# A change to a kernel

A Trainium2 kernel in raw Bass. Each change is traced through the code before it is run; then its result is given, and at the end why.

## The inputs

From the reference program:

~~~python
D_MODEL = 1024
BATCH = 1
SEQ = 256
DEPTH = 2
GRID_W = 64
CTX_LEN = 256
HEAD_DIM = 64
BLOCK = 128
WINDOW = 128
ROPE_BASE = 10000.0
NORM_EPS = 1e-6
NEG_INF = -1e30
N_BRANCH = 4
BRANCH_WIDTH = 256
RW_HEADS = 4
RW_WIDTH = RW_HEADS * HEAD_DIM
RW_DECAY_LORA = 64
RW_AAA_LORA = 64
RW_MV_LORA = 32
RW_GATE_LORA = 128
RW_GN_EPS = 64e-5
SW_HEADS = 4
SW_KV_HEADS = 2
MLA_HEADS = 4
MLA_NOPE = 64
MLA_ROPE = 32
MLA_V = 64
MLA_Q_RANK = 256
MLA_KV_RANK = 128
GA_HEADS = 4
GA_KV_HEADS = 2
D_FF = 3584
N_EXPERTS = 8
TOP_K = 2
D_FF_EXPERT = 3584
MOE_BLOCK = 128
IN_WIDTHS = (4 * RW_WIDTH,
             SW_HEADS * HEAD_DIM, SW_KV_HEADS * HEAD_DIM, SW_KV_HEADS * HEAD_DIM,
             MLA_Q_RANK, MLA_KV_RANK, MLA_ROPE,
             GA_HEADS * HEAD_DIM, GA_KV_HEADS * HEAD_DIM, GA_KV_HEADS * HEAD_DIM,
             N_BRANCH * D_MODEL)
kernel_name = 'hybrid_flow_backbone'
~~~

The reference program's inputs, by name, type and shape:

~~~text
x: float32 [1, 256, 1024]
c: float32 [1, 1024]
ctx: float32 [1, 256, 1024]
c_ctx: float32 [1024]
w_mod: float32 [2, 1024, 6144]
b_mod: float32 [2, 6144]
norm1: float32 [2, 1024]
norm2: float32 [2, 1024]
w_in: float32 [2, 1024, 6560]
w_branch: float32 [2, 4, 256, 1024]
w_out: float32 [2, 1024, 1024]
rw_mu: float32 [2, 2, 1024]
rw_w0: float32 [2, 2, 256]
rw_w1: float32 [2, 2, 256, 64]
rw_w2: float32 [2, 2, 64, 256]
rw_a0: float32 [2, 2, 256]
rw_a1: float32 [2, 2, 256, 64]
rw_a2: float32 [2, 2, 64, 256]
rw_v0: float32 [1, 256]
rw_v1: float32 [1, 256, 32]
rw_v2: float32 [1, 32, 256]
rw_g1: float32 [2, 256, 128]
rw_g2: float32 [2, 128, 256]
rw_k_k: float32 [2, 256]
rw_k_a: float32 [2, 256]
rw_r_k: float32 [2, 256]
rw_ln_w: float32 [2, 256]
rw_ln_b: float32 [2, 256]
sw_sink: float32 [2, 4]
mla_q_norm: float32 [2, 256]
mla_w_uq: float32 [2, 256, 384]
mla_kv_norm: float32 [2, 128]
mla_w_ukv: float32 [2, 128, 512]
ga_q_norm: float32 [2, 64]
ga_k_norm: float32 [2, 64]
ffn_w1: float32 [1, 1024, 3584]
ffn_w3: float32 [1, 1024, 3584]
ffn_w2: float32 [1, 3584, 1024]
moe_router: float32 [1, 1024, 8]
moe_w1: float32 [1, 8, 1024, 3584]
moe_w3: float32 [1, 8, 1024, 3584]
moe_w2: float32 [1, 8, 3584, 1024]
final_norm: float32 [1024]
~~~

## The kernel

This version passes the check below. Parts that the changes do not touch are left out, as marked.

~~~python
import numpy as np
import concourse.bass as bass
from concourse import mybir
from contextlib import ExitStack
P = 128
D = 1024
KD = D // P
CTX = 256
LAT = 256
TOK = CTX + LAT
DEPTH = 2
UW = 2048
UC = UW // KD
RING = 4
MOE_RING = 7
HALF = UW // 2
CH = 128
NCH = TOK // CH
HD = 64
EXPERTS = 8
FF = 3584
FT = FF // P
PAIRS = FF // UC
SLOTS = 128
# ... lines 25 to 31 stand in the diff
PASSES = EXPERTS + AGAIN
MOD_UNITS = 6 * D // UC
NEG = -1e30
F32 = mybir.dt.float32
I32 = mybir.dt.int32
F32R = mybir.dt.float32r
VEC = {}
_n = 0
for _name, _w in (("c", 8), ("cc", 8), ("b_mod", 96), ("norm1", 16), ("norm2", 16), ("final", 8), ("mu", 32),
                  ("w0", 8), ("a0", 8), ("v0", 2), ("k_k", 4), ("k_a", 4), ("r_k", 4), ("ln_w", 4), ("ln_b", 4),
                  ("mla_q", 4), ("mla_kv", 2), ("ga_q", 2), ("ga_k", 2), ("sink", 8), ("eps", 1), ("eps_kk", 1),
                  ("eps_gn", 1)):
    VEC[_name] = _n
    _n += _w
NVEC = _n
SM = {}
_n = 0
for _name, _w in (("w1", 256), ("a1", 256), ("g1", 256), ("v1", 64), ("w2", 256), ("a2", 256), ("g2", 256),
                  ("v2", 256), ("uq", 768), ("ukv", 512)):
    SM[_name] = _n
    _n += _w
NSM = _n
CN = {}
_n = 0
# ... lines 56 to 62 stand in the diff
FIRST_CN = CN["heads"]
PROJ_UNITS, MERGE_UNITS, OUT_UNITS = 10, 20, 4
MIXER_UNITS = PROJ_UNITS + MERGE_UNITS + OUT_UNITS
FFN_IN_UNITS, FFN_OUT_UNITS = 2 * PAIRS, FT // 2
NORM_MOD_COUNT = 5
EARLY_RING = 4
DENSE_UNITS = EARLY_RING + 2 * (MOD_UNITS - 2 * D // UC) + 2 * D // UC - NORM_MOD_COUNT + 2 * MIXER_UNITS + FFN_IN_UNITS + FFN_OUT_UNITS
EARLY_MODS = 2 * D // UC
EARLY_ORDER = [m for pair in range(EARLY_MODS // 2) for m in (pair, EARLY_MODS // 2 + pair)]
NORM_MODS = ([(1, EARLY_MODS + n) for n in range(3)], [(1, EARLY_MODS + 3 + n) for n in range(2)])
NORM_MOD_TILES = ((0, 4, 16), (30, 34))
assert NORM_MOD_COUNT == sum(len(mods) for mods in NORM_MODS)
ATTENTION_MODS = ([(0, m) for m in range(EARLY_MODS, MOD_UNITS)] + [(1, m) for m in range(EARLY_MODS)],
                  [(1, m) for m in range(EARLY_MODS + NORM_MOD_COUNT, MOD_UNITS)])
ATTENTION_IN = [EARLY_RING + PROJ_UNITS]
ATTENTION_IN.append(ATTENTION_IN[0] + len(ATTENTION_MODS[0]) + MERGE_UNITS + OUT_UNITS + FFN_IN_UNITS + FFN_OUT_UNITS
                    + PROJ_UNITS)
MOD_AT = {(0, m): n for n, m in enumerate(EARLY_ORDER[:EARLY_RING])}
for _at, _mods in zip(ATTENTION_IN, ATTENTION_MODS):
    MOD_AT.update({lm: _at + n for n, lm in enumerate(_mods)})
LAYER_UNITS = tuple([at - PROJ_UNITS + u for u in range(PROJ_UNITS)] + [at + len(mods) + u for u in range(rest)]
                    for at, mods, rest in zip(ATTENTION_IN, ATTENTION_MODS,
                                              (MERGE_UNITS + OUT_UNITS + FFN_IN_UNITS + FFN_OUT_UNITS,
                                               MERGE_UNITS + OUT_UNITS)))
assert LAYER_UNITS[1][-1] == DENSE_UNITS - 1
HALVES = [(u, b) for units in LAYER_UNITS for u in units for b in range(2)]
LAYER_END = (2 * len(LAYER_UNITS[0]), len(HALVES))
LAYER_START = (0, LAYER_END[0])
ATT_AT, GATE_AT = 8, 2 * PROJ_UNITS
OUT_AT = GATE_AT + 2 * MERGE_UNITS
FFN_AT = 2 * MIXER_UNITS
DOWN_AT = FFN_AT + 2 * FFN_IN_UNITS
NORM_MOD_AT = DENSE_UNITS + EXPERTS * MOE_UNITS
EARLY_AT = NORM_MOD_AT + NORM_MOD_COUNT
ALL_UNITS = EARLY_AT + EARLY_MODS - EARLY_RING
assert MOE_UNITS % MOE_RING == 0 and MOE_UNITS % AHEAD == 0 and AHEAD <= MOE_RING
NT = 44
# ... lines 100 to 142 left out
def backbone(nc, wstream, small, vecs, consts, router, xin, out, known):
# ... lines 144 to 146 left out
    with ctx:
# ... lines 148 to 184 left out
        bank = [ctx.enter_context(nc.psum_tensor(f"bank{i}", [P, TOK], F32)) for i in range(8)]
# ... lines 186 to 205 left out
        def C(name, n=128, at=0):
            return cn[:, CN[name] + at:CN[name] + at + n]
        def S(name, at=0, n=128):
# ... lines 209 to 322 left out
        xh = part("tokens_high", [P, KD, SLOTS], tile_at(8))
        xl = part("tokens_low", [P, KD, SLOTS], tile_at(10))
        gh = part("hidden_high", [P, FT, SLOTS], tile_at(14))
        xs = nc.alloc_sbuf_tensor_at("tokens", [P, KD, SMALL], F32, offset=tile_at(8))
        gs = nc.alloc_sbuf_tensor_at("hidden", [P, FT, SMALL], F32, offset=tile_at(14))
        gl = part("hidden_low", [P, FT, SLOTS], hT_at)
        def order_room(name, shape, at, dt=F32):
            return nc.alloc_sbuf_tensor_at(name, shape, dt, offset=hT_at + 4 * (FT * SLOTS + at))
# ... lines 331 to 333 left out
        count8, place8, room8, more8, until8, since8, left8 = (
            order_room(f"{name}8", [P, EXPERTS], 40 + EXPERTS * n)
            for n, name in enumerate(("count", "place", "room", "more", "until", "since", "left")))
        over8 = order_room("over8", [P, EXPERTS, EXPERTS], 96)
        chosen = order_room("chosen", [P, PASSES, EXPERTS], 160)
        chosen_of = order_room("chosen_of", [P, PASSES, EXPERTS], 272)
        halves_of = (T(10)[0:SMALL, :], T(11)[0:SMALL, :])
        gact = T(12).rearrange("p (a f) -> p a f", a=2)
        ghid = T(13).rearrange("p (a f) -> p a f", a=2)
        ys = part("y_rows_high", [P, D], tile_at(21))
        yl = part("y_rows_low", [P, D], tile_at(41))
        slot_gate = rs[:, 0:1]
        pm = T(23).rearrange("p (g t s) -> p g t s", g=2, t=2)
        ptg = part("slot_rows", [P, LAT], tile_at(24))
        past_layers, past_tables = vfirst_at, (cn_at + 4 * CN["sin64"] + 31) // 32 * 32
        gh2 = part("more_hidden", [P, FT, SLOTS], past_layers)
        ptg2 = part("more_slot_rows", [P, LAT], past_layers + 4 * FT * SLOTS)
        ghid2 = nc.alloc_sbuf_tensor_at("more_ghid", [P, UC], F32, offset=past_layers + 4 * (FT * SLOTS + LAT))
        x2 = part("more_tokens", [P, KD, SLOTS], past_tables)
        ys2 = part("more_rows_high", [P, D], past_tables)
        halves2 = nc.alloc_sbuf_tensor_at("more_halves", [P, 2, UW // KD * 2], F32, offset=past_tables + 4 * D)
        yl2 = part("more_rows_low", [P, D], past_tables + 4 * D)
        slot_gate2 = rs[:, 1:2]
        pm2 = T(ROWS).rearrange("p (g t s) -> p g t s", g=2, t=2)
        more_products, more_scalars, more_vectors = sem("more_products"), sem("more_scalars"), sem("more_vectors")
        by_name.update({s.name: s for s in (more_products, more_scalars, more_vectors)})
        e_products, e_scalars, e_vectors = sem("e_products"), sem("e_scalars"), sem("e_vectors")
        moe_used = sem("moe_used")
        half_out, half_added = sem("half_out"), sem("half_added")
        by_name.update({s.name: s for s in (e_products, e_scalars, e_vectors, moe_used)})
        def per_pass(s):
            return MOE_UNITS if s is moe_used else book.known.get(("pass", s.name), 1)
        def in_pass(i, *step):
            name, value = book.known.get(step, ("e_products", 1))
            s = by_name[name]
            return s, (i + 1) * per_pass(s) + value
        BOUNDARY = [(name, b) for name in ("y kept", "gathered kept", "gathered low") for b in range(2)] + \
            [(name, q) for name in ("next high", "next low") for q in range(AHEAD - (name == "next low"))]
# ... lines 372 to 378 stand in the diff
            book.known_next[mark] = book.reached(s)
            for step in BOUNDARY:
                name, value = book.marks.get((kind, *step), (None, 0))
                if name == s.name:
                    assert book.known_next.get(step, (name, value)) == (name, value), (step, kind)
                    book.known_next[step] = (name, value)
        block = ctx.enter_context(nc.Block())
        @block.sync
        def _(sp):
            sp.dma_start(vec[:], vecs).then_inc(vec_loaded, 16)
            for k in (0, KD // 2):
                sp.dma_start(xT[:, k:k + KD // 2, :], xin[:, k:k + KD // 2, :]).then_inc(x_loaded, 16)
            for u in range(RING):
                sp.dma_start(ring[:, u, :], wstream[u]).then_inc(unit_loaded[u], 16)
            scratch = {units[0] + u: l for l, units in enumerate(LAYER_UNITS) for u in (5, 6, 7)}
            assert all(u % RING for u in scratch)
            norm_mods_at = {LAYER_UNITS[0][OUT_AT // 2] + RING: (0, done("branch product", 0, 31)),
                            LAYER_UNITS[0][DOWN_AT // 2] + RING: (1, done("w3", 0, FT - 1))}
            for u in range(RING, DENSE_UNITS):
                if u in norm_mods_at:
                    part_, room_free = norm_mods_at[u]
                    sp.wait_ge(*room_free)
                    for i, t in enumerate(NORM_MOD_TILES[part_]):
                        sp.dma_start(norm_mod_room(t), wstream[NORM_MOD_AT + part_ * len(NORM_MODS[0]) + i])\
                            .then_inc(norm_mods_loaded, 16)
                sp.wait_ge(unit_used, u - RING + 1)
                if u in scratch:
                    sp.wait_ge(*done("hats", scratch[u], 1, 1))
                sp.dma_start(ring[:, u % RING, :], wstream[u]).then_inc(unit_loaded[u % RING], 16)
                if u == RING:
                    for i in range(EARLY_MODS - EARLY_RING):
                        sp.dma_start(early_room(i), wstream[EARLY_AT + i]).then_inc(early_mod_loaded[i], 16)
                if u == RING + 1:
                    sp.dma_start(cn[:, FIRST_CN:NCN], consts[:, FIRST_CN:NCN]).then_inc(const_loaded, 16)
                    sp.dma_start(sm[:], small[0]).then_inc(small_loaded, 16)
                    sp.dma_start(router_w[:], router).then_inc(router_loaded, 16)
            for s in range(MOE_RING):
# ... lines 416 to 455 left out
        def _(pe):
# ... lines 457 to 616 left out
            def kk_sums(l):
# ... lines 618 to 624 left out
                ins.then_inc(*tick(products, "kk sum", l))
# ... lines 626 to 868 left out
            def attention_in(l):
# ... lines 870 to 876 left out
                def head_sum(j):
                    pe.wait_ge(*done("group end", l, 7))
                    mm(bank[4 + j][:, own_cols], C("heads"), T(Y_ + j)[:, own_cols]).then_inc(*tick(products, "y sum", l, j))
# ... lines 880 to 888 left out
                def norm_sum(n):
# ... lines 890 to 896 left out
                    ins.then_inc(*tick(products, "prep sum", l, n))
# ... lines 898 to 1073 left out
            def merge(l):
# ... lines 1075 to 1128 left out
                if l:
                    pe.wait_ge(*done("logit rows kept"))
                    for t in range(2):
                        ins = mm(bank[7][:, t * EXPERTS:(t + 1) * EXPERTS], T(ROWS)[:, t * P:(t + 1) * P], C("sel8", 8))
# ... lines 1133 to 1139 left out
            def dense_ffn(l):
                pe.wait_ge(*done("mod", *NORM_MODS[0][-1]))
                for p in range(PAIRS):
# ... lines 1143 to 1222 left out
            def gather_more():
# ... lines 1224 to 1227 left out
                ins.then_inc(*tick(more_products, "more gathered"))
# ... lines 1229 to 1244 left out
            def expert_pass(i, wide_next=False):
                wide = not is_small(i)
                kind = "wide" if wide else "small"
                slots_next = SLOTS if wide_next else SMALL
                to = slice(0, SLOTS if wide else SMALL)
                full = isinstance(i, int) and i == LARGEST
                def here(*step):
                    return in_pass(i, kind, *step)
                def before(*step):
                    return in_pass(i - 1, *step)
                def hidden_ready(p):
                    return here("hidden low" if wide else "hidden kept", p)
# ... lines 1257 to 1288 left out
                def scatter_last(g):
                    if g < 2:
                        pe.wait_ge(*before("y kept", g))
                        pe.wait_ge(*before("gathered low" if wide else "gathered kept", g))
                    else:
                        pe.wait_ge(*here("added", g - 2))
                    if isinstance(i, int) and i == LARGEST + 1:
                        pe.wait_ge(*done("more y kept", 1))
                    scatter_rows(g, isinstance(i, int) and i == LARGEST + 1).then_inc(*tick(e_products, kind, "scattered", g))
                for p in range(PAIRS):
                    for b in range(2):
                        q = 2 * p + b
                        if q == 0:
                            pe.wait_ge(*before("gathered low" if wide else "gathered kept", 1))
                            if full:
# ... lines 1304 to 1309 left out
                        if wide:
                            by_unit(q, [(bank[3 + p % 2][:], (xh[:, 4 * b + k, :], xl[:, 4 * b + k, :]),
# ... lines 1312 to 1314 left out
                                    [(bank[6 + p % 2][:], x2[:, 4 * b + k, :], slice(k * TOK, (k + 1) * TOK),
                                      b == 0 and k == 0, b == 1 and k == 3) for k in range(4)] if full else (),
                                    () if not full or b else
                                    [done("more half added", p - 2) if p >= 2 else before("y kept", p)])
# ... lines 1319 to 1323 left out
                    if wide and p or p == PAIRS - 1:
                        turn_hidden(p - 1)
                    if full and p:
# ... lines 1327 to 1333 left out
                    if p == 5:
# ... lines 1335 to 1341 left out
                        if full:
                            pe.wait_ge(*done("more gates picked"))
                            pe.wait_ge(*here("added", 3))
                            for t in range(2):
                                mm(bank[1][:, LAT:LAT + 2], pm2[:, 1, t, :], C("ones", 2), t == 0, t == 1)
                            for t in range(2):
                                ins = nc.tensor.transpose(bank[1][:, t * P:(t + 1) * P], pm2[:, 0, t, :], C("ident"))
                            ins.then_inc(*tick(more_products, "more gates turned"))
                pe.wait_ge(*here("tokens picked"))
                for b in range(2):
                    pe.wait_ge(*(here("added", 3) if b else here("gates kept")))
                    if full and b:
                        pe.wait_ge(*done("more gates kept"))
                    gather_tokens(b, slots_next).then_inc(*tick(e_products, kind, "gathered", b))
                if isinstance(i, int) and i + 1 == LARGEST:
                    pe.wait_ge(*done("more tokens picked"))
                    gather_more()
                for q in range(PAIRS):
                    if q == 0:
                        pe.wait_ge(*hidden_ready(PAIRS - 5))
                        if full:
                            pe.wait_ge(*done("more hidden low", PAIRS - 5))
                            pe.wait_ge(*done("more half added", PAIRS - 1))
                    if q >= PAIRS - 4:
                        pe.wait_ge(*hidden_ready(q))
                        if full:
                            pe.wait_ge(*done("more hidden low", q))
                    if not wide:
                        small_unit(2 * PAIRS + q, [(bank[6 + n][rows(c), :], gs[:, 2 * q + c, :],
                                                    slice(c * D + n * 512, c * D + n * 512 + 512), q == 0, q == PAIRS - 1)
                                                   for n in range(2) for c in range(2)])
                    else:
                        by_unit(2 * PAIRS + q,
                                [(bank[6 + n][:], (gh[:, 2 * q + c, :], gl[:, 2 * q + c, :]),
                                  slice(c * D + n * 512, c * D + n * 512 + 512), q == 0 and c == 0, q == PAIRS - 1 and c == 1)
                                 for c in range(2) for n in range(2)],
                                here("low", 2 * PAIRS + q),
                                [(bank[n][:], gh2[:, 2 * q + c, :],
                                  slice(c * D + n * 512, c * D + n * 512 + 512), q == 0 and c == 0, q == PAIRS - 1 and c == 1)
                                 for c in range(2) for n in range(2)] if full else (),
                                [here("gathered low", b) for b in range(2)] if full and q == 0 else ())
                    if q == LAST_TURN:
                        turn_hidden(PAIRS - 1)
                        if full:
                            turn_more(PAIRS - 1)
                pass_end(e_products, kind)
            def final_sums(some):
                for k in some:
                    pe.wait_ge(*done("square", ("final",), k))
                    ins = token_sums(("final",), slice(CTX, TOK), 2, k, k == 0, k == KD - 1)
                if KD - 1 in some:
                    ins.then_inc(*tick(products, "mean square", ("final",)))
            pe.sem_inc(e_products, per_pass(e_products))
            pe.sem_inc(moe_used, MOE_UNITS)
            pe.wait_ge(*done("first picked"))
            for b in range(2):
                for t in range(2):
                    pe.wait_ge(*done("tokens kept", 2 * t + b))
                gather_tokens(b, SMALL).then_inc(*tick(products, "first gathered", b))
            for i in range(BIG_PASSES[-1] + 1):
                expert_pass(i, i + 1 in BIG_PASSES)
            with pe.Fori(BIG_PASSES[-1] + 1, EXPERTS) as i:
                expert_pass(i)
            pe.wait_ge(*done("over again"))
            again = pe.value_load(over_i[0:1, 0:1], min_val=0, max_val=AGAIN)
            with pe.If(again > 0):
                with pe.Fori(0, again) as j:
                    expert_pass(j + EXPERTS)
            for g in range(4):
                if g >= 2:
                    pe.wait_ge(*done("last added", g - 2))
                else:
                    pe.wait_ge(*in_pass(again + (EXPERTS - 1), "y kept", g))
                    pe.wait_ge(*in_pass(again + (EXPERTS - 1), "gathered kept", g))
                scatter_rows(g).then_inc(*tick(products, "last scattered", g))
                if g >= 1:
                    final_sums(range(2 * g - 2, 2 * g))
            final_sums(range(6, 8))
            spread_root(("final",), slice(CTX, TOK), 2)
        @block.scalar
        def _(act):
# ... lines 1423 to 1436 left out
            def squares(tag, cols, after, b=0, first_weights=None, begin=KD):
# ... lines 1438 to 1445 left out
                if tag == ("n2", 1):
                    act.wait_ge(*done("logit rows"))
                    f(T(ROWS)[:, 0:LAT], bank[5][:, 0:LAT], ACT.Copy).then_inc(*tick(scalars, "logit rows kept"))
# ... lines 1449 to 1525 left out
            for l in range(DEPTH):
# ... lines 1527 to 1580 left out
                for i, t in enumerate(IN_ORDER):
# ... lines 1582 to 1594 left out
                    if i == 4:
                        act.wait_ge(*done("kk sum", l))
# ... lines 1597 to 1700 left out
                def norm_root(n):
                    name, tiles, width = norm_jobs[n]
                    ncols = slice(key_only(l, name), TOK)
                    act.wait_ge(*done("prep sum", l, n))
# ... lines 1705 to 1837 left out
            for i in (0, 2, 1, 3):
                act.wait_ge(*done("tokens turned", i))
                f(ftm[:, i // 2, i % 2 * 512:i % 2 * 512 + 512], bank[TURN_BANK[i]][:], ACT.Copy)\
                    .then_inc(*tick(scalars, "tokens kept", i))
            def expert_pass(i, wide_next=False):
                wide = not is_small(i)
                kind = "wide" if wide else "small"
                to = slice(0, SLOTS if wide else SMALL)
                full = isinstance(i, int) and i == LARGEST
                book.again(e_scalars)
                def here(*step):
                    return in_pass(i, kind, *step)
# ... lines 1850 to 1861 left out
                def next_high(q):
                    if not wide_next:
# ... lines 1864 to 1869 left out
                def keep_hidden(p):
                    keep((gh if wide else gs)[:, 2 * p:2 * p + 2, :],
                         bank[5 - 3 * (p % 2)][:, 0:LAT].rearrange("p (k t) -> p k t", k=2)[:, :, to], ("hidden turned", p),
                         "hidden kept", p)
# ... lines 1874 to 1878 left out
                def second_half(p):
# ... lines 1880 to 1882 left out
                    f(halves_of[p % 2], bank[3 + p % 2][SMALL:SLOTS, :], ACT.Copy).then_inc(half_out, 1)
# ... lines 1884 to 1886 left out
                def more_half(p):
                    if p >= 2:
                        act.wait_ge(*done("more hidden", p - 2))
                    f(halves2[0:SMALL, p % 2, :], bank[6 + p % 2][SMALL:SLOTS, :], ACT.Copy)\
# ... lines 1891 to 1895 left out
                def keep_more(p):
                    act.wait_ge(*done("more turned", p))
                    f(gh2[:, 2 * p:2 * p + 2, 0:SMALL],
                      bank[5 - 3 * (p % 2)][:, LAT:TOK].rearrange("p (k t) -> p k t", k=2)[:, :, 0:SMALL], ACT.Copy)\
                        .then_inc(*tick(more_scalars, "more hidden kept", p))
                f(es[:, 2:3], V("eps"), ACT.Silu)
                for p in range(PAIRS):
                    high(2 * p + AHEAD)
                    if wide:
                        gate(p)
                        if full:
# ... lines 1907 to 1914 left out
                    if full:
                        more_gate(p)
                    if full and p:
                        act.wait_ge(*done("more turned", p - 1))
                    if wide and p or p == PAIRS - 1:
                        keep_hidden(p - 1)
                    if full and p:
                        keep_more(p - 1)
                    if p == 5:
                        act.wait_ge(*here("gates turned"))
                        f(slot_gate, bank[0][:, LAT:LAT + 1], ACT.Copy)
                        keep(ptg[:, :], bank[0][:, 0:LAT], ("gates turned",), "gates kept")
                        if full:
                            act.wait_ge(*done("more gates turned"))
                            f(slot_gate2, bank[1][:, LAT:LAT + 1], ACT.Copy)
                            f(ptg2[:, :], bank[1][:, 0:LAT], ACT.Copy).then_inc(*tick(more_scalars, "more gates kept"))
                for b in range(2):
                    slots_next = SLOTS if wide_next else SMALL
                    act.wait_ge(*here("spent", 2 * PAIRS - 1))
                    keep((xh if wide_next else xs)[:, 4 * b:4 * b + 4, :], bank[b][:, 0:4 * slots_next].rearrange("p (k t) -> p k t", k=4), ("gathered", b),
                         "gathered kept", b)
                if isinstance(i, int) and i + 1 == LARGEST:
                    act.wait_ge(*done("more gathered"))
                    f(x2[:, :, 0:SMALL], bank[3][:].rearrange("p (k t) -> p k t", k=KD), ACT.Copy)\
                        .then_inc(*tick(more_scalars, "more tokens kept"))
                for q in range(2 * PAIRS + AHEAD, MOE_UNITS):
                    high(q)
                    if q == 2 * PAIRS + AHEAD + LAST_TURN:
                        if full:
                            act.wait_ge(*done("more turned", PAIRS - 1))
                        keep_hidden(PAIRS - 1)
                        if full:
                            keep_more(PAIRS - 1)
                for q in range(AHEAD):
                    if q == AHEAD - 1:
                        act.wait_ge(*here("gates kept"))
# ... lines 1951 to 1954 left out
                        if full:
# ... lines 1956 to 1959 left out
                act.wait_ge(*(here("next high", AHEAD - 1) if wide_next else here("y high", 1)))
                f(es[:, 3:4], V("eps"), ACT.Copy).then_inc(*tick(e_scalars, kind, "pass left"))
                pass_end(e_scalars, kind)
            for b in range(2):
                act.wait_ge(*done("first gathered", b))
                f(xs[:, 4 * b:4 * b + 4, :], bank[b][:, 0:4 * SMALL].rearrange("p (k t) -> p k t", k=4),
                  ACT.Copy).then_inc(*tick(scalars, "first kept", b))
# ... lines 1967 to 1970 left out
            for i in range(BIG_PASSES[-1] + 1):
                expert_pass(i, i + 1 in BIG_PASSES)
            with act.Fori(BIG_PASSES[-1] + 1, EXPERTS) as i:
# ... lines 1974 to 1981 left out
        def _(dve):
# ... lines 1983 to 1988 left out
            def chain(ins):
                fresh[0] += 1
                ins.then_inc(*tick(vectors, "chain", fresh[0]))
                own()
# ... lines 1993 to 2016 left out
            def pick_largest(n):
                pick = (pick1, pick2)[n]
                chain(vx.reduce_max(top[:, n, :], logit[:], AX.X))
                chain(vx.tensor_tensor(pick[:], logit[:], top[:, n, :].unsqueeze(2).to_broadcast([P, 2, 8]), ALU.is_equal))
# ... lines 2021 to 2025 left out
            def keep_first(n):
                pick = (pick1, pick2)[n]
                chain(vx.scalar_tensor_tensor(pick[:], scan8[:], 1.5, pick[:], ALU.is_lt, ALU.mult))
# ... lines 2029 to 2201 left out
            def running_sums(l, d, j):
                dve.wait_ge(*done("decay", l, d, j))
                w, s = X(d, LW_, j), X(d, Q_, j)
                chain(vx.tensor_scalar(w, w, -float(np.exp(-0.5)), None, ALU.mult))
# ... lines 2206 to 2289 left out
            def mask_blocks(l, n):
# ... lines 2291 to 2301 left out
                step(vx.tensor_tensor(FG_of[n % 2][:, 0], DD[:, 1], mask("eye64"), ALU.add), "F1", l, n)
# ... lines 2303 to 2321 left out
            def solve(l, n):
# ... lines 2323 to 2348 left out
                step(vx.tensor_tensor(FG_of[n % 2][:, 1], DD[:, 0], mask("eye64"), ALU.add), "G1", l, n)
# ... lines 2350 to 2364 left out
            def head_norm(l):
# ... lines 2366 to 2368 left out
                for j in range(2):
                    dve.wait_ge(*done("y sum", l, j))
# ... lines 2371 to 2587 left out
            def pick_more():
                for t in range(2):
                    for at in (0, SMALL):
                        ins = vx.tensor_scalar(pm2[:, 0, t, at:at + SMALL], C("iota", SMALL, SLOTS),
                                               pass_rank[:, t, LARGEST:LARGEST + 1], None, ALU.is_equal)
                return ins
            def pick_more_gates():
                for t in range(2):
                    for at in (0, SMALL):
                        ins = vx.tensor_scalar(pm2[:, 1, t, at:at + SMALL], C("iota", SMALL, SLOTS),
                                               pass_rank[:, t, LARGEST:LARGEST + 1], pass_gate[:, t, LARGEST:LARGEST + 1],
                                               ALU.is_equal, ALU.mult)
                return ins
            def slot_parts(wide):
                return [(slice(0, SLOTS), C("iota", SLOTS))] if wide else \
                    [(slice(a, a + SMALL), C("iota", SMALL)) for a in (0, SMALL)]
            def pick_tokens(e, wide):
                for t in range(2):
                    for at, numbers in slot_parts(wide):
                        ins = vx.tensor_scalar(pm[:, 0, t, at], numbers, pass_rank[:, t, bass.ds(e, 1)], None,
                                               ALU.is_equal)
                return ins
            dve.wait_ge(*done("ranks"))
            chain(vx.tensor_tensor(rank8[:], bank[6][:, 0:16].rearrange("p (t e) -> p t e", t=2), picked[:], ALU.mult))
            chain(vx.tensor_scalar(rank8[:], rank8[:], 1.0, None, ALU.subtract))
            chain(vx.tensor_copy(pass_rank[:, :, 0:1], rank8[:, :, 0:1]))
            step(pick_tokens(0, False), "first picked")
            step(vx.memset(ptg[:, :].bitcast(F32), 0.0), "slot rows cleared")
            own()
            dve.sem_inc(e_vectors, per_pass(e_vectors))
            dve.wait_ge(*done("top exp"))
            chain(vx.tensor_scalar(top[:, 0, :], topd[:], 1.0, None, ALU.add))
            chain(vx.reciprocal(top[:, 0, :], top[:, 0, :]))
            chain(vx.tensor_tensor(top[:, 1, :], topd[:], top[:, 0, :], ALU.mult))
            chain(vx.tensor_tensor(gate8[:], pick1[:], top[:, 0, :].unsqueeze(2).to_broadcast([P, 2, 8]), ALU.mult))
            chain(vx.tensor_tensor(scan8[:], pick2[:], top[:, 1, :].unsqueeze(2).to_broadcast([P, 2, 8]), ALU.mult))
            chain(vx.tensor_tensor(gate8[:], gate8[:], scan8[:], ALU.add))
            chain(vx.tensor_copy(pass_gate[:, :, 0:1], gate8[:, :, 0:1]))
            step(vx.tensor_copy(count8[:], bank[6][:, 16:24]), "counts")
            dve.wait_ge(*done("counts"))
            def by_rows_of(v, n):
                return v.unsqueeze(1).to_broadcast([P, n, EXPERTS])
            def by_columns_of(v, n):
                return v.unsqueeze(2).to_broadcast([P, n, EXPERTS])
            def order_experts():
                vx.memset(over_f[:], 0.0)
                chain(vx.scalar_tensor_tensor(left8[:], count8[:], 8.0, C("lane8", 8), ALU.mult, ALU.subtract))
                chain(vx.tensor_scalar(left8[:, 0:1], left8[:, 0:1], 16.0 * TOK, None, ALU.add))
# ... lines 2636 to 2644 stand in the diff
                for n in (2, 3):
                    chain(vx.scalar_tensor_tensor(more8[:], left8[:], n * SMALL + 0.5, more8[:], ALU.is_gt, ALU.add))
            def turns():
                chain(vx.tensor_tensor_scan(until8[:], C("ones", 8), more8[:], 0.0, ALU.mult, ALU.add))
                chain(vx.tensor_tensor(since8[:], until8[:], more8[:], ALU.subtract))
                chain(vx.tensor_copy(over_f[:, 0:1], until8[:, 7:8]))
                chain(vx.scalar_tensor_tensor(room8[:], since8[:], -float(SMALL), room8[:], ALU.mult, ALU.add))
# ... lines 2652 to 2658 stand in the diff
                chain(vx.tensor_tensor(chosen[:, n:n + m, :], by_rows_of(until8[:], m), by_columns_of(C("iota", m), m),
                                       ALU.is_gt))
                chain(vx.tensor_tensor(chosen_of[:, n:n + m, :], by_rows_of(since8[:], m), by_columns_of(C("iota", m), m),
                                       ALU.is_le))
                chain(vx.tensor_tensor(chosen[:, n:n + m, :], chosen[:, n:n + m, :], chosen_of[:, n:n + m, :], ALU.mult))
            def tables(t, some):
                for table, column in ((rank8, pass_rank), (gate8, pass_gate)):
                    chain(vx.tensor_tensor(chosen_of[:, some, :], chosen[:, some, :],
                                           by_rows_of(table[:, t, :], some.stop - some.start), ALU.mult))
                    chain(vx.reduce_sum(column[:, t, some.start + 1:some.stop + 1], chosen_of[:, some, :], AX.X))
            def shifts():
                n, m = EXPERTS - 1, AGAIN + 1
                chain(vx.tensor_tensor(chosen_of[:, n:n + m, :], chosen[:, n:n + m, :], by_rows_of(room8[:], m), ALU.mult))
                chain(vx.reduce_sum(shift_of[:], chosen_of[:, n:n + m, :], AX.X))
                chain(vx.scalar_tensor_tensor(shift_of[:], C("iota", m), float(SMALL), shift_of[:], ALU.mult, ALU.add))
                for t in range(2):
                    chain(vx.tensor_tensor(pass_rank[:, t, EXPERTS:PASSES + 1], pass_rank[:, t, EXPERTS:PASSES + 1],
                                           shift_of[:], ALU.subtract))
            def experts_of(some):
                chain(vx.tensor_tensor(chosen_of[:, some, :], chosen[:, some, :],
                                       by_rows_of(C("lane8", 8), some.stop - some.start), ALU.mult))
                chain(vx.reduce_sum(over_f[:, some.start + 2:some.stop + 2], chosen_of[:, some, :], AX.X))
            def experts_once():
                experts_of(once)
                step(vx.tensor_copy(over_i[:, 1:EXPERTS + 1], over_f[:, 1:EXPERTS + 1]), "over")
            def experts_again():
                experts_of(further)
                chain(vx.tensor_copy(over_i[:, EXPERTS + 1:PASSES + 2], over_f[:, EXPERTS + 1:PASSES + 2]))
                step(vx.tensor_copy(over_i[:, 0:1], over_f[:, 0:1]), "over again")
            once, further = slice(0, EXPERTS - 1), slice(EXPERTS - 1, PASSES)
            beside = (order_experts, choose, lambda: tables(0, once), lambda: tables(1, once), experts_once)
            beside_full = (rooms, turns, choose_again, lambda: tables(0, further), lambda: tables(1, further), shifts,
                           experts_again)
            def add_rows(g):
                rows_of = acc[:, 2 * g:2 * g + 2, :]
                return vx.tensor_tensor(rows_of, rows_of, bank[g % 2][:].rearrange("p (c t) -> p c t", c=2), ALU.add)
            def pick_gates(i):
                for t in range(2):
                    for at, numbers in slot_parts(not is_small(i)):
                        ins = vx.tensor_scalar(pm[:, 1, t, at], numbers, pass_rank[:, t, bass.ds(i, 1)],
                                               pass_gate[:, t, bass.ds(i, 1)], ALU.is_equal, ALU.mult)
                return ins
            def expert_pass(i, wide_next=False):
                wide = not is_small(i)
                first = isinstance(i, int) and i == 0
                full = isinstance(i, int) and i == LARGEST
                kind = "wide" if wide else "small"
                slots_next = SLOTS if wide_next else SMALL
                book.again(e_vectors)
                def here(*step):
                    return in_pass(i, kind, *step)
# ... lines 2710 to 2720 left out
                def hidden_low(p):
# ... lines 2722 to 2724 left out
                    dve.wait_ge(*here("hidden kept", p))
# ... lines 2726 to 2754 left out
                def more_hidden_low(p):
                    dve.wait_ge(*done("more hidden kept", p))
                    vx.tensor_tensor(gh2[:, 2 * p:2 * p + 2, SMALL:SLOTS],
# ... lines 2758 to 2760 left out
                if full:
                    vx.memset(ghid2[SMALL:SLOTS, :], 0.0)
# ... lines 2763 to 2767 left out
                for p in range(PAIRS):
                    low(2 * p + AHEAD)
                    if wide:
                        hidden(p)
                        if full:
# ... lines 2773 to 2780 left out
                    if full and p:
                        dve.wait_ge(*done("more hidden kept", p - 1))
                    if wide and p or p == PAIRS - 1:
                        hidden_low(p - 1)
                    if full:
# ... lines 2786 to 2791 left out
                    if p == 2:
                        pick_gates(i).then_inc(*tick(e_vectors, kind, "gates picked"))
                        if full:
# ... lines 2795 to 2797 left out
                    if full and 3 <= p < 3 + len(beside_full):
                        beside_full[p - 3]()
                    if p == 9:
                        dve.wait_ge(*here("gates turned"))
                        pick_tokens(i + 1, wide_next).then_inc(*tick(e_vectors, kind, "tokens picked"))
                        if isinstance(i, int) and i + 1 == LARGEST:
                            pick_more().then_inc(*tick(more_vectors, "more tokens picked"))
                for b in range(2):
                    if not wide_next:
                        book.leave_out(e_vectors)
                        continue
                    dve.wait_ge(*here("gathered kept", b))
                    dve.wait_ge(*here("hidden", PAIRS - 1))
                    vx.tensor_tensor(xl[:, 4 * b:4 * b + 4, :], bank[b][:].rearrange("p (k t) -> p k t", k=4),
                                     xh[:, 4 * b:4 * b + 4, :].bitcast(F32), ALU.subtract)\
                        .then_inc(*tick(e_vectors, kind, "gathered low", b))
                if isinstance(i, int) and i + 1 == LARGEST:
                    dve.wait_ge(*done("more tokens kept"))
                    vx.tensor_tensor(x2[:, :, SMALL:SLOTS], bank[3][:].rearrange("p (k t) -> p k t", k=KD),
                                     x2[:, :, 0:SMALL].bitcast(F32), ALU.subtract)\
                        .then_inc(*tick(more_vectors, "more tokens low"))
                for q in range(2 * PAIRS + AHEAD, MOE_UNITS):
                    low(q)
                    if q == 2 * PAIRS + AHEAD + LAST_TURN:
                        if full:
                            dve.wait_ge(*done("more hidden kept", PAIRS - 1))
                        hidden_low(PAIRS - 1)
                        if full:
                            more_hidden_low(PAIRS - 1)
                for q in range(AHEAD - 1):
                    if not wide_next:
# ... lines 2829 to 2832 left out
                for n in range(2):
                    dve.wait_ge(*here("y high", n))
                    half_of = slice(n * 512, (n + 1) * 512)
                    vx.scalar_tensor_tensor(yl[:, half_of], bank[6 + n][:], slot_gate,
                                            ys[:, half_of].bitcast(F32), ALU.mult, ALU.subtract)\
                        .then_inc(*tick(e_vectors, kind, "y kept", n))
                if full:
                    for n in range(2):
                        dve.wait_ge(*done("more y high", n))
                        half_of = slice(n * 512, (n + 1) * 512)
                        vx.scalar_tensor_tensor(yl2[:, half_of], bank[n][:], slot_gate2,
                                                ys2[:, half_of].bitcast(F32), ALU.mult, ALU.subtract)\
                            .then_inc(*tick(more_vectors, "more y kept", n))
                dve.wait_ge(*here("y kept", 1))
                vx.memset(mx[:, 3:4], 0.0)
                pass_end(e_vectors, kind)
            for i in range(BIG_PASSES[-1] + 1):
                expert_pass(i, i + 1 in BIG_PASSES)
            with dve.Fori(BIG_PASSES[-1] + 1, EXPERTS) as i:
# ... lines 2852 to 2869 left out
def layouts(x, ctx, c, c_ctx, w_mod, b_mod, norm1, norm2, w_in, w_branch, w_out, rw_mu, rw_w0, rw_w1, rw_w2,
# ... lines 2871 to 2875 left out
    def put(tiles):
        nonlocal n
        k, _, w = tiles.shape
        for b in range(2):
            stream[n].reshape(P, 2, KD, P)[:, b, :k, :max(0, min(P, w - b * P))] = tiles[:, :, b * P:b * P + P].transpose(1, 0, 2)
        n += 1
# ... lines 2882 to 2885 left out
    def by_columns(m, c0=0, c1=None):
        t = m.reshape(-1, P, m.shape[1])
        for a in range(c0, m.shape[1] if c1 is None else c1, UC):
            put(t[:, :, a:a + UC])
    def swap_heads(cols):
        return np.concatenate([np.arange(HD) + cols + HD * h for h in (0, 2, 1, 3)])
    def projections(l):
        w = w_in[l]
        t = w.reshape(KD, P, -1)
        for i in IN_ORDER[::2]:
            put(t[:, :, i * P:i * P + UC])
        put(t[:, :, 1536:1792])
        put(np.concatenate([t[:, :, 1792:1920], np.zeros((KD, P, HD), np.float32), t[:, :, 1920:1952]], 2))
        put(t[:, :, swap_heads(1952)])
        put(np.concatenate([t[:, :, 2208:2336], t[:, :, 1280:1408]], 2))
        put(t[:, :, swap_heads(1024)])
        side_by_side(np.concatenate([t[:, :, 2336:2464], t[:, :, 1408:1536]], 2))
    def merge(l):
        gates = w_in[l].reshape(KD, P, -1)[:, :, 2464:]
        wb = w_branch[l].reshape(KD, P, D)
        for cp in range(4):
            for i in range(4):
                put(gates[:, :, i * D + cp * UC:i * D + (cp + 1) * UC])
            put(wb[:, :, cp * UC:(cp + 1) * UC])
# ... lines 2910 to 2923 left out
    for a in range(0, FF, UC):
        put(ffn_w1[0].reshape(KD, P, FF)[:, :, a:a + UC])
        put(ffn_w3[0].reshape(KD, P, FF)[:, :, a:a + UC])
# ... lines 2927 to 2933 left out
    for i in range(EXPERTS):
        wide = e[i, :2 * PAIRS].reshape(PAIRS, 2, P, KD // 2, 2, UC)
        for n, m in enumerate((moe_w1, moe_w3)):
            wide[:, :, :, :, n] = m[0, i].reshape(2, KD // 2, P, PAIRS, UC).transpose(3, 0, 2, 1, 4)
        e[i, 2 * PAIRS:].reshape(PAIRS, P, 2, D)[:] = moe_w2[0, i].reshape(PAIRS, 2, P, D).transpose(0, 2, 1, 3)
# ... lines 2939 to 2979 left out
def constants():
    cn = np.zeros((P, NCN), np.float32)
    def put(name, m):
        cn[:m.shape[0], CN[name]:CN[name] + m.shape[1]] = m
    row, col = np.arange(P)[:, None], np.arange(P)[None, :]
    put("ident", (row == col) * 1.0)
    put("ones", np.ones((P, P)))
    put("heads", (row // HD == col // HD) * 1.0)
    put("tri", (row <= col) * 1.0)
    for name, upper in (("0", True), ("1", False)):
        strict = (row < col) if upper else (row > col)
        near = row // 16 == col // 16
        put("strict" + name, strict * 1.0)
        put("incl" + name, (strict | (row == col)) * 1.0)
        put("near" + name, np.tile((strict & near)[:HD, :HD], (2, 1)) * 1.0)
        put("far" + name, np.tile((strict & ~near)[:HD, :HD], (2, 1)) * 1.0)
    put("eye64", np.tile(np.eye(HD), (2, 1)))
    def angles(rot):
        r = np.repeat(np.arange(LAT // 64, dtype=np.float32), 64)
        q = np.tile(np.arange(64, dtype=np.float32), LAT // 64)
        nf = rot // 4
        inv = (np.float32(10000.0) ** (-np.arange(nf, dtype=np.float32) / np.float32(nf))).astype(np.float32)
        return np.concatenate([r[:, None] * inv, q[:, None] * inv], 1).T.astype(np.float32)
    def turn(rot):
        h = rot // 2
        m = np.zeros((rot, rot))
        m[np.arange(h) + h, np.arange(h)] = -1
        m[np.arange(h), np.arange(h) + h] = 1
        return m
    a = angles(HD)
    put("cos64", np.tile(np.cos(a), (4, 1)))
    put("sin64", np.tile(np.sin(a), (4, 1)))
    put("rot64", np.kron(np.eye(2), turn(HD)))
    a = angles(32)
    put("cos96", np.concatenate([np.ones((HD, LAT)), np.tile(np.cos(a), (2, 1))]))
    put("sin96", np.concatenate([np.zeros((HD, LAT)), np.tile(np.sin(a), (2, 1))]))
    m = np.zeros((96, 96))
    m[HD:, HD:] = turn(32)
    put("rot96", m)
    q = np.arange(LAT)[:, None]
    k = np.arange(LAT)[None, :]
    band = np.where(np.abs(q - k) <= 128, 0.0, NEG)
# ... lines 3022 to 3027 stand in the diff
    return cn
def kernel(**inputs):
    import concourse.bacc as bacc
    from concourse.bass_utils import run_bass_kernel_spmd as run
    stream, small, vecs, router, xin = layouts(**{k: np.asarray(v) for k, v in inputs.items()})
    arrays = {"wstream": stream, "small": small, "vecs": vecs, "consts": constants(), "router": router, "xin": xin}
    steps = {}
    for _ in range(2):
        nc = bacc.Bacc("TRN2", target_bir_lowering=False, num_devices=1)
        aps = [nc.dram_tensor(k, a.shape, mybir.dt.from_np(a.dtype), kind="ExternalInput").ap()
               for k, a in arrays.items()]
        out = nc.dram_tensor("out", (P, KD, LAT), F32, kind="ExternalOutput").ap()
        steps = backbone(nc, *aps, out, steps)
    r = run(nc, [arrays], core_ids=[0])
    got = np.asarray(r.results[0]["out"])
    return np.ascontiguousarray(got.transpose(2, 1, 0).reshape(1, LAT, D))
~~~

## The check

Each version is built for the chip and then run in the instruction-level simulator with its race detector on. The run must end, and the outputs must be finite and agree with the reference within bounds. A version can fail by a data race, a semaphore race, a deadlock, NaN or inf, wrong values, a read of memory that it has not written, or a refusal by the build. The simulator fills memory that was never written with NaN and refuses most reads of bytes that still belong to an earlier tile.

## Change 1, to the kernel above

~~~diff
--- before.py
+++ after.py
@@ -25,7 +25,9 @@
 MOE_UNITS = 3 * PAIRS
 AHEAD = 3
 SMALL = SLOTS // 2
-BIG_PASSES = (1, 2)
+BIG_PASSES = (1, 3)
+BIG_PLACES = (1, 2)
+PLACE_OF_PASS = (1, 3, 2, 4, 5, 6, 7)
 LARGEST = BIG_PASSES[0]
 LAST_TURN = 2
 AGAIN = 5
@@ -56,7 +58,7 @@
 for _name, _w in (("ones", 128), ("sel", 4), ("ident", 128), ("heads", 128), ("rot64", 128), ("rot96", 128), ("tri", 128),
                   ("cos64", 256), ("sin64", 256), ("cos96", 256), ("sin96", 256), ("band", 512),
                   ("strict0", 128), ("strict1", 128), ("incl0", 128), ("incl1", 128),
-                  ("near0", 64), ("near1", 64), ("far0", 64), ("far1", 64), ("eye64", 64), ("iota", 256), ("lane8", 8), ("sel8", 8)):
+                  ("near0", 64), ("near1", 64), ("far0", 64), ("far1", 64), ("eye64", 64), ("iota", 256), ("lane8", 8), ("sel8", 8), ("place", 7)):
     CN[_name] = _n
     _n += _w
 NCN = _n
@@ -372,7 +374,7 @@
         def is_small(i):
             return not isinstance(i, int) or i not in BIG_PASSES
         def small_turn(i):
-            return PAIRS * (i if isinstance(i, int) and i == 0 else i - len(BIG_PASSES))
+            return PAIRS * (i - (sum(b < i for b in BIG_PASSES) if isinstance(i, int) else len(BIG_PASSES)))
         def pass_end(s, kind):
             mark = ("pass", s.name)
             assert book.known_next.get(mark, book.reached(s)) == book.reached(s), (mark, kind)
@@ -2636,9 +2638,9 @@
                 chain(vx.tensor_tensor(over8[:], by_rows_of(left8[:], 8), by_columns_of(left8[:], 8), ALU.is_gt))
                 chain(vx.reduce_sum(place8[:], over8[:], AX.X))
             def rooms():
-                chain(vx.tensor_scalar(room8[:], place8[:], BIG_PASSES[0] - 0.5, float(SLOTS - SMALL), ALU.is_gt, ALU.mult))
-                chain(vx.scalar_tensor_tensor(room8[:], place8[:], BIG_PASSES[-1] + 0.5, room8[:], ALU.is_lt, ALU.mult))
-                chain(vx.tensor_scalar(more8[:], place8[:], float(LARGEST), float(SMALL), ALU.is_equal, ALU.mult))
+                chain(vx.tensor_scalar(room8[:], place8[:], BIG_PLACES[0] - 0.5, float(SLOTS - SMALL), ALU.is_gt, ALU.mult))
+                chain(vx.scalar_tensor_tensor(room8[:], place8[:], BIG_PLACES[-1] + 0.5, room8[:], ALU.is_lt, ALU.mult))
+                chain(vx.tensor_scalar(more8[:], place8[:], float(BIG_PLACES[0]), float(SMALL), ALU.is_equal, ALU.mult))
                 chain(vx.tensor_tensor(room8[:], room8[:], more8[:], ALU.add))
                 chain(vx.tensor_tensor(left8[:], count8[:], room8[:], ALU.subtract))
                 chain(vx.tensor_scalar(more8[:], left8[:], SMALL + 0.5, None, ALU.is_gt))
@@ -2652,7 +2654,7 @@
                 chain(vx.tensor_scalar(room8[:], room8[:], float(SMALL), None, ALU.add))
             def choose():
                 n = EXPERTS - 1
-                chain(vx.tensor_tensor(chosen[:, 0:n, :], by_rows_of(place8[:], n), by_columns_of(C("iota", n, 1), n),
+                chain(vx.tensor_tensor(chosen[:, 0:n, :], by_rows_of(place8[:], n), by_columns_of(C("place", n), n),
                                        ALU.is_equal))
             def choose_again():
                 n, m = EXPERTS - 1, AGAIN + 1
@@ -3022,6 +3024,7 @@
     put("band", np.concatenate([band[:P], band[P:]], 1))
     put("iota", np.tile(np.arange(256.0), (P, 1)))
     put("sel8", (row % 32 == np.arange(8)[None, :]) * 1.0)
+    put("place", np.tile(np.array(PLACE_OF_PASS, np.float64), (P, 1)))
     put("lane8", np.tile(np.arange(8.0), (P, 1)))
     place = np.arange(4)[None, :]
     put("sel", ((row % 32 == place % 2) & (row // 32 % 2 == place // 2)) * 1.0)
~~~

### Trace

1. The hunks in diff order.
 - Constants: `BIG_PASSES` goes from (1, 2) to (1, 3). `BIG_PLACES = (1, 2)` and `PLACE_OF_PASS` are new. `LARGEST` stays 1.
 - `CN` gains a 7-column entry "place" after "sel8".
 - `small_turn` counts the big passes below an integer i.
 - `rooms()` takes `BIG_PLACES` where it took `BIG_PASSES` and `LARGEST`; it writes room8 and more8.
 - `choose()` compares place8 with `C("place", 7)` in place of iota 1..7.
 - `constants()` fills "place" on all 128 partitions.
 - Indirectly, the `range(BIG_PASSES[-1] + 1)` loops now have four static trips, and the kinds of neighbouring passes change.

2. Table of passes, from `expert_pass(i, i + 1 in BIG_PASSES)`.
 - Before: pass 0 small with wide_next, pass 1 wide and full with wide_next, pass 2 wide without it, passes 3 to 7 small.
 - After: pass 0 small with wide_next, pass 1 wide and full without it, pass 2 small with it, pass 3 wide without it, passes 4 to 7 small in `Fori(4, 8)`.
 - Two facts follow. No wide pass has wide_next any longer, and the full pass is now followed by a small one.

3. Does the choice of experts still match the passes? Row r of `chosen` belongs to pass r+1. `PLACE_OF_PASS` gives pass 1 place 1, pass 2 place 3, pass 3 place 2, and passes 4 to 7 places 4 to 7. Pass 0 takes expert 0 by `rank8[:, :, 0:1]`. Wide rooms go to places above 0.5 and below 2.5, so places 1 and 2, which run in passes 1 and 3. The extra SMALL goes to place 1, pass 1, the full pass. These numbers agree.

4. Who writes "place" before its read? `put("place", ...)` fills the host array, and the DMA `cn[:, FIRST_CN:NCN]` covers the new columns, since NCN grows by 7 with it. Is it overwritten by the later tenants at `past_tables`? From "sin64" to "iota" lie 256+256+256+512+4*128+4*64+64 = 2112 floats, 8448 bytes. x2 and ys2 with yl2 use at most 4096+4096 = 8192 bytes, plus at most 31 bytes of rounding. `halves2` starts at +4096 and has 2*512 floats, ending at 8192 too. "place" lies beyond them and is safe. The growth is 28 bytes per partition.

5. Do the half_out and half_added counts hold? With PAIRS = 14, `small_turn(0)` = 0, `small_turn(2)` = 14*(2-1) = 14, and `small_turn(4)` with a register is 14*(4-2) = 28. Passes 0, 2, 4 are the first, second and third small ones, and `second_half` increments once per p, so each base matches. For the repeated passes, 8-2 = 6 follows pass 7's 5. The counts close.

6. Does the split-off second part survive at pass 2? `scatter_last` in pass `LARGEST + 1` = 2 waits for `done("more y kept", 1)` in a branch that does not depend on wide. It then calls `scatter_rows` with the extra flag. The DVE's `if full:` at the end of pass 1 writes yl2 and ticks that name. A small pass 2 has no printed use of ys2, yl2 or ptg2 beyond this scatter. The order holds.

7. Boundary names. A wide pass waits for `before("gathered low", 1)`. Here `before` is `in_pass(i - 1, *step)` without a kind, and the name is filled by the `BOUNDARY` loop from `book.marks.get((kind, *step))`. The small passes 0 and 2 tick `"gathered low"` with kind "small", so the boundary entry exists. For a wide pass the lookup gives (None, 0) and is skipped. The entries into passes 1 and 3 therefore have a real wait.

8. Within the full pass, who guards banks 0 and 1? PE does `gather_tokens(b, slots_next)` for b = 0, 1. ACT reads `bank[b][:, 0:4 * slots_next]` into xs as "gathered kept". PE then issues, for q = 0 of the down projection, extra products into `bank[n]`, n = 0, 1, from gh2, with the guard `[here("gathered low", b) for b in range(2)] if full and q == 0`. What meets that guard at i = 1?

9. `here("gathered low", b)` looks up ("wide", "gathered low", b). Its only printed tick is in the DVE's loop, after `if not wide_next: book.leave_out(e_vectors); continue`. Passes 1 and 3 are the only wide ones, and both take the continue. `leave_out` is given only the semaphore, no name, so no printed line makes a mark of that name. Its body is left out, but it has nothing from which to form the key. `in_pass` then does `book.known.get(step, ("e_products", 1))`. The guard turns into a wait for e_products to reach 2*per_pass + 1, PE's own semaphore at its first step of this pass, which an earlier PE tick such as a scatter meets. The second build does not help, because the key is absent from the first build's marks as well.

10. Is the ordering closed by another wait? The down projection's q = 0 waits for `hidden_ready(PAIRS - 5)`, that is ("hidden low", 9), for more hidden low 9, and for more half added 13. ACT's part of hidden 9 is done at p = 10 of its loop, and `more_gate(13)` also belongs to the p loop. ACT's "gathered kept" copies stand after that whole loop. `here("low", 28)` is unit 28's low part; the DVE takes it in the p loop, since its later loop begins at unit 31. None of these follows ACT's reads of bank 0 and bank 1. The down projection's own `hidden_ready(q)` waits for hidden 10 and later come at q >= 10, too late.

11. Did pass 1 have this order before? With wide_next True, the DVE waited for "gathered kept", subtracted from `bank[b]`, and ticked ("wide", "gathered low", b), so PE was held until both readers were done. With wide_next False, PE's first extra product into bank 0 and ACT's copy out of bank 0 have no edge between them, and bank 1 is the same. The PSUM page of the Trainium skill says two engines on one bank and quadrant at once raise a collision, with wrong data for the reader. PE's main products into banks 6 and 7 come first in issue order, which gives time and no order.

12. Could it hang instead? The fallback value is low and is met by PE's earlier work, so no cycle arises here. A build refusal would need a check in the left-out book code; the printed lookup takes a default without complaint.

13. Weighing. The arithmetic of places, turns and constants holds. The full pass, now with a small successor, loses the guard between ACT's "gathered kept" read of banks 0 and 1 and PE's extra down products there. The missing edge exists on every schedule, so the race detector should report a PSUM race in pass 1, before any output is compared. Wrong values would be the later sign of the same fault.

Verdict before the run: it fails with a data race (chance of passing: 9 in 100).

### Result

The version failed with a data race.

~~~text
PsumBankConflict: PSUM bank conflict (core 0): PE WRITE(bank0) and the earlier Activation READ(bank0) both use PSUM bank 0, partitions 0-31, and nothing orders them: the earlier instruction is Activation instruction #1374 and engine PE is only synchronized with Activation instructions through #1369.
Prior Instruction I-21366 : ACT Activation wait:S[e_products]>=61 out=[dt.float32@tokens_71_set:[[512, 128], [1, 256]]] in=[dt.float32@bank0_set:[[512, 128], [1, 256]], 0, 1, 0] func=ActivationFunctionType.Copy  update:S[e_scalars]++1
Current Instruction I-15811 :  PE Matmult wait:S[e_products]>=43 out=[dt.float32@bank0_set:[[512, 128], [1, 512]]] in=[dt.float32r@weights_high_50_set+2048:[[4096, 128], [1, 512]], dt.float32r@more_hidden_90_set:[[3584, 128], [1, 128]]] start_tensor_calc=True stop_tensor_calc=False tile_size=(128, 128) tile_position=(0, 0) 
~~~

## Trying a fix

Steps 8 to 11 found this. The PE write (I-15811) waits e_products>=43, the fallback 2*21+1; the Activation read (I-21366), #1374, waits e_products>=61, while PE knows only #1369. With wide_next False, the guard must name "gathered kept", the last reader's mark.

~~~diff
--- before.py
+++ after.py
@@ -1382,5 +1382,6 @@
                                   slice(c * D + n * 512, c * D + n * 512 + 512), q == 0 and c == 0, q == PAIRS - 1 and c == 1)
                                  for c in range(2) for n in range(2)] if full else (),
-                                [here("gathered low", b) for b in range(2)] if full and q == 0 else ())
+                                [here("gathered low" if wide_next else "gathered kept", b) for b in range(2)]
+                                if full and q == 0 else ())
                     if q == LAST_TURN:
                         turn_hidden(PAIRS - 1)
~~~

ACT ticks ("wide", "gathered kept", b) after each copy out of banks 0 and 1, and nothing else reads the gathered rows when the next pass is small, so both extra products become ordered. PE has issued both gathers before this wait, so no cycle should arise. No count or space changes. The remaining risk is a second fault in left-out code that assumes a wide successor to the full pass, or a small pass 2 beside the split-off scatter. Chance of passing: 77 in 100.

The patched version passed the check.

The run confirms that the new wait orders ACT's copies out of banks 0 and 1 before the extra down products, and that no second fault showed in the simulator; the patched version was not run on a chip. The patch cures the race and keeps the whole change. The feared trouble with the split-off scatter did not appear.

## Why change 1 failed

The deciding rule is in the message and in the PSUM page of the Trainium skill: two engines must be ordered per bank and quadrant. Before the change the full pass had `wide_next` True, so the DVE's "gathered low" tick, which itself follows ACT's copy, held PE back from both banks.

The skill page says such an overlap raises `PSUM_COLLISION` and spoils the reader. An overlap on a chip would therefore harm the run, though whether these two meet in time is not run.

The trace in hindsight. Step 9 decided it: the guard's only printed tick is skipped, and the lookup falls back to PE's own semaphore. Steps 10 and 11 hold as well: no other printed wait covers the copy, and the pair on bank 0 is the one reported.

Steps 9 and 12 rested on the left-out book code; the value of the reported wait and the completed build settle those doubts. Step 11's remark that the main products into banks 6 and 7 come first rests on the unprinted `by_unit`. The pass of the patched version supports steps 3 to 7 on places, space, turn counts, the second part and boundary names in the simulator.

To carry over. When a change alters which passes are wide or what follows them, check for every wait by name that its tick is still made in that variant, and what the lookup's default becomes if it is not.
